# A change to a kernel

A Trainium2 kernel in raw Bass. Each change is traced through the code before it is run; then its result is given, and at the end why.

## The inputs

From the reference program:

~~~python
D_MODEL = 1024
BATCH = 1
SEQ = 512
DEPTH = 2
N_MIX_HEADS = 16
HEAD_DIM = D_MODEL // N_MIX_HEADS
N_HEADS_DIL = 6
DILATED_PAIRS = ((128, 1), (512, 4), (2048, 16))
N_HEADS_DIFF = 4
DIFF_QK_DIM = HEAD_DIM // 2
N_HEADS_SB = 6
D_MIX = (N_HEADS_DIL + N_HEADS_DIFF + N_HEADS_SB) * HEAD_DIM
IN_SIZES = (N_HEADS_DIL * HEAD_DIM,) * 3 + (N_HEADS_DIFF * 2 * DIFF_QK_DIM,) * 2 + (N_HEADS_DIFF * HEAD_DIM,) + (N_HEADS_SB * HEAD_DIM,) * 3
D_IN = sum(IN_SIZES)
D_FF = 2816
Q_BLOCK = 128
NORM_EPS = 1e-6
N_NORMS = 6
D_MIX_2 = D_MODEL
HG_WIDTH = D_MIX_2 // 2
HG_HEAD_DIM = 128
HG_HEADS = HG_WIDTH // HG_HEAD_DIM
HG_CHUNK = 64
NSA_WIDTH = D_MIX_2 - HG_WIDTH
NSA_HEAD_DIM = 64
NSA_HEADS = NSA_WIDTH // NSA_HEAD_DIM
NSA_KV_GROUPS = 2
NSA_HPG = NSA_HEADS // NSA_KV_GROUPS
CMP_BLOCK = 32
CMP_STRIDE = 16
CMP_HIDDEN = 128
SLC_BLOCK = 64
SLC_TOPK = 16
SLC_LOCAL = 2
WINDOW = 512
Q_BLOCK_2 = 64
N_BUCKETS = 32
MAX_DISTANCE = 128
ALPHA = (2.0 * DEPTH) ** 0.25
def setup_inputs(seed=0):
    out = dict(first_inputs(seed))
    for name, value in second_inputs(seed + 1).items():
        if name != "x":
            out[name + "_2"] = value
    return out
def setup_inputs(seed=0):
    import zlib
    import numpy as np
    out = dict(_drawn_inputs(seed))
    spreads = {}
    factors = {'diff_subln_gain': 3.321,
     'hg_lb_param_2': 4.544,
     'hg_norm_w_2': 8.0,
     'cmp_pos_k_2': 64.0,
     'cmp_pos_v_2': 47.011,
     'rel_bias_2': 8.0}
    for name, (base, spread) in spreads.items():
        noise = np.random.default_rng([zlib.crc32(name.encode()), seed]).standard_normal(out[name].shape)
        drawn = base * np.exp(spread * noise) if base else spread * noise
        out[name] = __import__('jax').numpy.asarray(drawn.astype(out[name].dtype))
    for name, factor in factors.items():
        out[name] = (out[name] * factor).astype(out[name].dtype)
    return out
~~~

## The kernel

This version passes the check below. Parts that the changes do not touch are left out, as marked.

~~~python
from contextlib import ExitStack
import math
import numpy as np
import concourse.bass as bass
from concourse import mybir
F32 = mybir.dt.float32
F32R = mybir.dt.float32r
BF16 = mybir.dt.bfloat16
ALU = mybir.AluOpType
ACT = mybir.ActivationFunctionType
AX_X = mybir.AxisListType.X
P = 128
S = 512
NT = S // P
# ... lines 15 to 29 left out
DH = 64
# ... lines 31 to 33 left out
HG = 4
NSA = 8
LEVELS = 7
# ... lines 37 to 40 left out
class Layout:
    def __init__(self, tensor, width):
        self.tensor, self.width, self.at = tensor, width, 0
    def take(self, n):
        a = self.at
        self.at += n
        assert self.at <= self.width, (self.at, self.width)
        return self.tensor[:, a:self.at]
def triangle(a):
    return [0, 512, 896, 1152][a]
def build(nc, t):
    ctx = ExitStack()
    with ctx:
        bank = [ctx.enter_context(nc.psum_tensor(f"bank{i}", [P, 512], F32)) for i in range(8)]
        base = -(-nc.sbuf_base // 64) * 64
        def at(name, floats, shape, dt=F32):
            n = int(np.prod(shape[1:])) * (2 if dt == BF16 else 4)
            assert base + 4 * floats + n <= nc.sbuf_usable_end, name
            return nc.alloc_sbuf_tensor_at(name, shape, dt, offset=base + 4 * floats)
        xT = at("xT", 0, [P, KD, S])
        yT = at("yT", 4096, [P, KD, S])
        hH = at("hH", 8192, [P, KD, S], F32R)
        hL = at("hL", 12288, [P, KD, S], F32R)
        ring = at("ring", 16384, [P, NSLOT, WIDE])
        wH = at("wH", 18432, [P, NSLOT, WIDE], F32R)
        wL = at("wL", 20480, [P, NSLOT, WIDE], F32R)
        work = at("work", 22528, [P, 3072])
        small = at("small", 25600, [P, 512])
        mats = at("mats", 26112, [P, 7, P])
        matsb = at("matsb", 27008, [P, 2, P], BF16)
        M = 27136
        guH = at("guH", M, [P, KF, S], F32R)
        guL = at("guL", M + KF * S, [P, KF, S], F32R)
        early = at("early", 8192, [P, KD, S])
        spareH = at("spareH", M + (2 * KF - 4) * S, [P, WIDE], F32R)
        spareL = at("spareL", M + (2 * KF - 2) * S, [P, WIDE], F32R)
        gfull = at("gfull", M + 2 * KF * S, [P, 2, S])
        MW = ((nc.sbuf_usable_end - base) // 4 - M - S) // 16 * 16
        spH = at("spH", M + 16 * S, [P, 2, 1280], F32R)
        spL = at("spL", M + 16 * S + 2560, [P, 2, 1280], F32R)
        negR = at("negR", M + MW - 2 * P, [P, 2, P], F32R)
        acc = at("acc", M + MW, [P, S])[:, :]
        mix = at("mix", M, [P, MW])
        projT = mix[:, 0:16 * S].rearrange("p (c s) -> p c s", c=16)
        nsem = {}
        def sem(name):
            nsem[name] = ctx.enter_context(nc.semaphore(name))
            return nsem[name]
# ... lines 89 to 128 left out
        o_ready = sem("o_ready")
        o_taken = sem("o_taken")
        z_ready = sem("z_ready")
        z_abs = sem("z_abs")
        z_exp = sem("z_exp")
        z_ln = sem("z_ln")
        z_sp = sem("z_sp")
        z_cum = sem("z_cum")
        z_parts = sem("z_parts")
        z_w = sem("z_w")
        z_pv = sem("z_pv")
        d_sq = sem("d_sq")
        d_sum = sem("d_sum")
        d_rs = sem("d_rs")
        d_out = sem("d_out")
        y_done = sem("y_done")
        tile_done = sem("tile_done")
        early_out = sem("early_out")
        c_ready = sem("c_ready")
        w_in1 = sem("w_in1")
        win = sem("win")
        c_hid = sem("c_hid")
        c_act = sem("c_act")
        c_out = sem("c_out")
        c_done = sem("c_done")
        c_norm = sem("c_norm")
        c_zero = sem("c_zero")
        c_half = sem("c_half")
        c_turn = sem("c_turn")
        c_back = sem("c_back")
        f_act = sem("f_act")
        f_dve = sem("f_dve")
        k_turn = sem("k_turn")
        k_back = sem("k_back")
        suf_ready = sem("suf_ready")
        suf_exp = sem("suf_exp")
        kd_ready = sem("kd_ready")
        dec_ready = sem("dec_ready")
        dec_exp = sem("dec_exp")
        q_dec = sem("q_dec")
# ... lines 169 to 175 stand in the diff
        hsq = sem("hsq")
        hsum = sem("hsum")
        hrs = sem("hrs")
        hout = sem("hout")
        hmix = sem("hmix")
        silu_g = sem("silu_g")
        gate_ready = sem("gate_ready")
        sc = Layout(work, 3072)
        sq = sc.take(2 * S).rearrange("p (b s) -> p b s", b=2)
        lnv = sc.take(S)
        rs = sc.take(S)
        tmp = sc.take(2 * S).rearrange("p (b s) -> p b s", b=2)
        gnext = small[:, 344:352]
        rlog = small[:, 340:344]
        rcol = small[:, 336:340]
        NEG1, MEAN, HEAD_MEAN, NEG_FROM, IDENT, AFTER, MASK = range(7)
        onesD, blk64, negL, ident, negones = (mats[:, i, :] for i in (MEAN, HEAD_MEAN, NEG_FROM, IDENT, NEG1))
        def slot_sem(eng, n, i=0, per=0):
            eng.wait_ge(slot_in[n % NSLOT], i * (16 * per // NSLOT) + 16 * (n // NSLOT + 1))
        def landed(eng, n, i=0, per=0):
            eng.wait_ge(w_lo, i * per + (n + 1))
        spares = set()
        def parts_of(n, per=0):
            if per == 0 and n in spares:
                return spareH[:, :], spareL[:, :]
            return wH[:, n % NSLOT, :], wL[:, n % NSLOT, :]
        def product(eng, out, n, c0, c1, hi, lo, first, last, per=0):
            a, b = (v[:, c0:c1] for v in parts_of(n, per))
            eng.matmul(out, a, hi, start=first, stop=False)
            eng.matmul(out, a, lo, start=False, stop=False)
            return eng.matmul(out, b, hi, start=False, stop=last)
        def load(eng, n, src, width, i=0, per=0):
            if per or n >= NSLOT:
                eng.wait_ge(w_lo, i * per + (n - NSLOT + 1))
            eng.dma_start(ring[:, n % NSLOT, 0:width], src).then_inc(slot_in[n % NSLOT], 16)
        def stream(eng, layer, arr, first, count, n0, width):
            def src(k):
                return arr[bass.ds(layer, 1), bass.ds(k, 1), :, 0:width].rearrange("a b p n -> (a b p) n")
            loops = count // NSLOT
# ... lines 215 to 226 left out
        def hi(eng, n, width=WIDE, i=0, per=0):
# ... lines 228 to 233 left out
        def lo(eng, n, width=WIDE, i=0, per=0):
# ... lines 235 to 247 left out
        def add_squares(eng, r, m, i=0, per=0):
# ... lines 249 to 257 left out
            eng.tensor_tensor(acc, acc, sq[:, m % 2, :], ALU.add).then_inc(sq_used, 1)
        def sum_x_squares(eng, p):
            eng.wait_ge(xsq_ready, 8 * p + 8)
            eng.tensor_reduce(acc, yT[:, :, :].rearrange("p c s -> p s c"), AX_X, ALU.add).then_inc(xsq_summed, 1)
# ... lines 262 to 267 left out
        def pe_stat_in(eng, p, columns=False):
# ... lines 269 to 274 left out
        def act_root(eng, q, eps, on=6):
# ... lines 276 to 294 left out
        def rest(eng, h0, m, gains):
# ... lines 296 to 298 left out
            else:
                eng.scalar_tensor_tensor(hL[:, m, :], xT[:, m, :], gains[:, m:m + 1], hH[:, m, :],
                                         ALU.mult, ALU.subtract).then_inc(h_ready, 1)
        def scaled(eng, n, m, g):
            if n + m >= 2:
                eng.wait_ge(x_ready, n + m - 1)
            eng.scalar_tensor_tensor(tmp[:, m % 2, :], yT[:, m, :], g[:, m:m + 1], rs,
                                     ALU.mult, ALU.mult).then_inc(t_ready, 1)
        def moved(eng, n, m, b):
            eng.wait_ge(t_ready, n + m + 1)
            if b is None:
                eng.tensor_tensor(xT[:, m, :], xT[:, m, :], tmp[:, m % 2, :], ALU.add).then_inc(x_ready, 1)
            else:
                eng.tensor_scalar(xT[:, m, :], tmp[:, m % 2, :], b[:, m:m + 1], None, ALU.add).then_inc(x_ready, 1)
        def dve_post(eng, q, n, g, h0=None, gains=None, b=None):
# ... lines 314 to 322 left out
        def pair_of(eng, n, h0, banks=(0, 2)):
# ... lines 324 to 331 left out
        def pe_ffn(eng, c, n0, h0, free, stat=None):
# ... lines 333 to 381 left out
        def act_y(eng, r, n1, per_tile, m, i=0, per=0):
# ... lines 383 to 385 left out
        def dve_y(eng, r, m, i=0, per=0):
# ... lines 387 to 395 left out
        def act_silu(eng, c, n0, stat=None):
# ... lines 397 to 451 left out
        def dve_ffn(eng, c, n0, scaled):
            steps = 3 if scaled else 2
            with eng.Fori(0, KF // 2) as i:
                for k in range(2):
# ... lines 456 to 458 left out
                    if scaled:
                        eng.wait_ge(slots_done, i * 4 + (n0 + 2 * k + 1))
                        eng.tensor_tensor(tmp[:, k, :], bank[k][:, :], rs, ALU.mult).then_inc(g_scaled, 1)
                    eng.wait_ge(slots_done, i * 4 + (n0 + 2 * k + 2))
                    if scaled:
                        eng.tensor_tensor(full, up, rs, ALU.mult).then_inc(gsteps, 1)
# ... lines 465 to 468 left out
                    eng.tensor_tensor(full, tmp[:, k, :], up, ALU.mult).then_inc(gsteps, 1)
# ... lines 470 to 478 left out
        def pe_proj_T(eng, n0, a, z, banks, h0=None, stat=None):
# ... lines 480 to 498 left out
        def dve_proj_T(eng, j):
            eng.wait_ge(slots_done, (n_in + j if j < T_FIRST else late_slot(j - T_FIRST)) + 1)
            p = T_ORDER[j]
            eng.scalar_tensor_tensor(projT[:, p, :], bank[j % 3 if j < T_FIRST else 6][:, :], T_SCALES[p], rs,
                                     ALU.mult, ALU.mult).then_inc(tp_free, 1)
        def pe_late(eng, half):
            s, part = divmod(half, 2)
# ... lines 506 to 523 left out
        def pe_proj_N(eng, n0, banks, w=512, per=(2, 2, 2, 2), taken=None):
# ... lines 525 to 540 left out
        def dve_proj_N(eng, n0, banks, dst, w=512, slots=4, scale=None):
            eng.wait_ge(slots_done, n0 + slots)
            for b in range(NT):
                if scale is None:
                    eng.tensor_copy(dst[:, b, :], bank[banks[b]][:, 0:w]).then_inc(vp_free, 1)
                else:
                    eng.tensor_scalar(dst[:, b, :], bank[banks[b]][:, 0:w], scale[:, b:b + 1], None,
                                      ALU.mult).then_inc(vp_free, 1)
        V1 = yT[:, :, :].rearrange("p c s -> p (c s)").rearrange("p (b n) -> p b n", b=NT)
        sc = Layout(mix, MW)
# ... lines 551 to 581 left out
        def pe_soft(eng):
# ... lines 583 to 627 left out
            for u in range(len(units) + LAG + 1):
# ... lines 629 to 638 left out
                for half in late_halves(u):
                    pe_late(eng, half)
            mean_square(1)
            z_pair(eng, 0, (1, 3, 2))
        def dve_soft(eng):
            def post(u):
# ... lines 645 to 650 left out
                if n == 4:
                    for g in range(2):
                        second = prob[c + 2 + g][:, 0:w]
                        eng.tensor_scalar(second, second, stat[:, 34 + c + g:35 + c + g], negcol,
                                          ALU.mult, ALU.mult).then_inc(p_second, 1)
                for g in range(2):
                    mine, r = prob[c + g][:, 0:w], stat[:, 32 + c + g:33 + c + g]
                    if n == 4:
                        eng.wait_ge(p_second, 2 * (u - NT * DIL // 2) + g + 1)
                        eng.scalar_tensor_tensor(mine, mine, r, prob[c + 2 + g][:, 0:w],
                                                 ALU.mult, ALU.add).then_inc(p_norm, 1)
                    else:
                        eng.tensor_scalar(mine, mine, r, None, ALU.mult).then_inc(p_norm, 1)
            def take(pair):
                b = bank[HEADS_OUT][:, :]
                if pair < DIL // 2:
                    eng.wait_ge(o_hi, pair + 1)
                    eng.tensor_tensor(OUT_L[pair], b, OUT_H[pair], ALU.subtract).then_inc(o_taken, 1)
                else:
                    n = pair - DIL // 2
                    eng.wait_ge(d_rs, 2 * n + 2)
                    eng.scalar_tensor_tensor(dfull[:, n, :], b, subg, lnv, ALU.mult, ALU.mult).then_inc(o_taken, 1)
            for u in range(len(units) + LAG + 2):
# ... lines 674 to 677 left out
                if u < len(units):
                    pair, i = units[u]
                    w = (i + 1) * P
                    for k in range(first_map[u], len(maps)):
# ... lines 682 to 687 left out
                        eng.tensor_tensor_reduce(prob[k % PR][:, 0:w], bank[k % 4][:, 0:w],
                                                 tab1[:, 2 * pair + g, S - w:S], 1.0, 3.0e38, ALU.add, ALU.min,
# ... lines 690 to 702 left out
            def take(pair):
                eng.wait_ge(o_ready, pair + 1)
                b = bank[HEADS_OUT][:, :]
                if pair < DIL // 2:
                    eng.activation(OUT_H[pair], b, ACT.Copy).then_inc(o_hi, 1)
                else:
                    if pair > DIL // 2:
                        eng.wait_ge(d_sum, pair - DIL // 2)
                    eng.activation(dsq, b, ACT.Square).then_inc(d_sq, 1)
# ... lines 712 to 749 left out
        def z_pair(eng, pair, parts=(0, 1, 3, 2)):
# ... lines 751 to 800 left out
        def dve_stick(eng):
            def take(pair):
                eng.wait_ge(o_hi, DIL // 2 + pair + 1)
                eng.tensor_tensor(OUT_L[5 + pair], bank[7][:, :], OUT_H[5 + pair],
                                  ALU.subtract).then_inc(o_taken, 1)
            def softplus(h, a):
                c0, c1 = zcols(a, a * P, S)
                sp = softp[:, h % 2, triangle(a):triangle(a) + c1 - c0]
                eng.scalar_tensor_tensor(sp, zb(h, a)[:, c0:c1], 0.0, sp, ALU.max, ALU.add).then_inc(z_sp, 1)
# ... lines 810 to 849 left out
            def take(pair):
                eng.wait_ge(z_pv, 2 * pair + 2)
                eng.activation(OUT_H[5 + pair], bank[7][:, :], ACT.Copy).then_inc(o_hi, 1)
# ... lines 853 to 871 left out
        def pe_tile(eng, out, n0, per, m, made, parts_h, parts_l, qs=None):
            for q in range(per) if qs is None else qs:
                slot, pos = divmod(m * per + q, 8)
# ... lines 875 to 887 left out
        def pe_early1(eng, m, qs=None):
# ... lines 889 to 909 left out
        def dve_out1(eng):
            eng.wait_ge(early_out, KD)
            for m in range(KD):
                eng.wait_ge(*tile_end(n_out + A1, B1, m, KD - 1))
                eng.tensor_tensor(yT[:, m, :], bank[4 + m % 2][:, :], early[:, m, :], ALU.add).then_inc(y_done, 1)
# ... lines 915 to 931 left out
        def start_layer(block):
            names = sorted(nsem, key=lambda name: nsem[name].num)
            cuts = [0] + [names.index([n for n in names if n in found][k]) for k in (3, 6, 9)] + [len(names)]
            def clear(eng, quarter):
                mine = names[cuts[quarter]:cuts[quarter + 1]]
                first = 0
                for k in range(1, len(mine) + 1):
                    if k == len(mine) or nsem[mine[k]].num != nsem[mine[k - 1]].num + 1:
                        eng.sem_clear(range(nsem[mine[first]].num, nsem[mine[k - 1]].num + 1))
                        first = k
                for name in mine:
# ... lines 943 to 958 left out
        spares.add(2)
# ... lines 960 to 1030 left out
        with nc.Fori(0, DEPTH) as layer:
            with nc.Block() as block:
# ... lines 1033 to 1085 left out
                def _(dve):
                    sum_x_squares(dve, 0)
                    dve.wait_ge(par_in, 64)
                    dve.tensor_scalar(ghalf, gcol, 0.5, None, ALU.mult).then_inc(seq, 1)
                    dve.tensor_tensor(lamprod, lam_in[:, 0:64].rearrange("p (a n) -> p a n", a=2),
                                      lam_in[:, 64:128].rearrange("p (a n) -> p a n", a=2), ALU.mult).then_inc(seq, 1)
                    dve.wait_ge(seq, 2)
                    dve.tensor_reduce(lamtmp[:, 0:2], lamprod, AX_X, ALU.add).then_inc(seq, 1)
                    dve.tensor_scalar(subg, subg, small[:, 99:100], None, ALU.mult).then_inc(seq, 1)
# ... lines 1095 to 1099 left out
                    dve_post(dve, 1, 0, ghalf[:, 8:16], 8, gcol[:, 16:24])
                    sum_x_squares(dve, 1)
                    dve.wait_ge(rs_ready, 3)
                    for j in range(T_FIRST):
                        dve_proj_T(dve, j)
                    dve.wait_ge(r_steps, 2)
                    dve_proj_N(dve, n_in + T_FIRST, V_BANKS[0], V1[:, :, 0:512], scale=rcol)
                    dve_proj_N(dve, n_in + T_FIRST + 4, V_BANKS[1], V1[:, :, 512:1024], scale=rcol)
                    dve.wait_ge(par_ready, 1)
                    dve.tensor_tensor(lamtmp[:, 4:5], lamtmp[:, 3:4], lamtmp[:, 2:3], ALU.subtract).then_inc(seq, 1)
                    dve.wait_ge(seq, 5)
                    dve.tensor_scalar(negcol, lamtmp[:, 4:5], lam_in[:, 128:129], None, ALU.subtract).then_inc(seq, 1)
                    dve.wait_ge(seq, 6)
                    dve.wait_ge(tab_in, 16)
                    dve_soft(dve)
                    dve_stick(dve)
                    dve_out1(dve)
                    dve_post(dve, 3, 8, gcol[:, 24:32], 16, gcol[:, 32:40])
                    sum_x_squares(dve, 2)
                    dve.wait_ge(rs_ready, 5)
                    dve_ffn(dve, 1, n_ffn1, True)
                    dve_ys(dve, 2)
                    dve_post(dve, 5, 16, ghalf[:, 40:48], 24, gnext)
                @block.gpsimd
                def _(pool):
                    pool_ffn(pool, n_ffn0)
                    los(pool, n_in + 2, n_out + 2)
                    pool_diff(pool)
                    los(pool, n_out + 2, n_ffn1 + 2)
                    pool_ffn(pool, n_ffn1)
                    lo(pool, n_next + 2)
            with nc.Block() as block:
                start_layer(block)
        HQ, HGT, NQ, KCM, VCM, KSL, KWI = 0, 4, 8, 12, 13, 14, 15
        yflat = yT[:, :, :].rearrange("p c s -> p (c s)")
        sc = Layout(mix, MW)
        sc.take(16 * S)
        forget_at = sc.at
        LF = sc.take(2048).rearrange("p (b n) -> p b n", b=NT)
        HV = sc.take(2048).rearrange("p (b n) -> p b n", b=NT)
# ... lines 1140 to 1146 stand in the diff
        g1, b1, g2, b2 = (small[:, 8 * n:8 * n + 8] for n in range(4))
        flags = sc.take(4)
        vg = sc.take(NT * VG).rearrange("p (b n) -> p b n", b=NT)
        gate = sc.take(NT * 24).rearrange("p (b n) -> p b n", b=NT)
        chid = sc.take(128).rearrange("p (k n) -> p k n", k=2)
        kcmp = sc.take(32)
        vcmp = sc.take(128)
        valid = sc.take(1)
        both_at = sc.at
        winK = sc.take(32 * NCMP).rearrange("p (i n) -> p i n", i=16)
        winV = sc.take(32 * NCMP).rearrange("p (i n) -> p i n", i=16)
        w1k = yflat[:, 0:2048].rearrange("p (i n) -> p i n", i=16)
        w1v = yflat[:, 2048:4096].rearrange("p (i n) -> p i n", i=16)
        sc.at = both_at
        kN = sc.take(2048).rearrange("p (b n) -> p b n", b=NT)
        kT = sc.take(2048).rearrange("p (h s) -> p h s", h=HG)
# ... lines 1163 to 1169 stand in the diff
        T2 = mix[:, t_at + 2048:t_at + 4096].rearrange("p (b n) -> p b n", b=NT)
        logA, logB = kT[:, 0, :], kT[:, 1, :]
        lbp0, lbp1 = T2[:, 2, :], T2[:, 3, :]
        E = yflat[:, 0:2048].rearrange("p (r n) -> p r n", r=2)
        QI = yflat[:, 3584:4096].rearrange("p (r s) -> p r s", r=4)
        KDE = yflat[:, 2048:3584].rearrange("p (b n) -> p b n", b=3)
        def wide(v):
            return v.unsqueeze(1).broadcast_to([P, NT, 512])
        def step(ins, count):
            ins.then_inc(count, 1)
        def dve_forget(eng):
            eng.wait_ge(slots_done, n_in2 + 3)
            step(eng.tensor_tensor(T1[:, 0, :], lbp1, lbp0, ALU.subtract), f_dve)
            dve_windows(eng, 1)
            eng.wait_ge(f_act, 3)
            step(eng.scalar_tensor_tensor(T1[:, 1, :], T1[:, 0, :], 0.0, T1[:, 1, :], ALU.max, ALU.add), f_dve)
            eng.wait_ge(f_dve, 2)
            step(eng.tensor_scalar(logB, T1[:, 1, :], flags[:, 1:2], None, ALU.mult), f_dve)
            step(eng.tensor_tensor(T1[:, 2, :], T1[:, 0, :], T1[:, 1, :], ALU.subtract), f_dve)
            eng.wait_ge(f_dve, 4)
            step(eng.tensor_scalar(logA, T1[:, 2, :], flags[:, 0:1], flags[:, 2:3], ALU.mult, ALU.add), f_dve)
            eng.wait_ge(f_dve, 5)
        def dve_forget_gates(eng):
            eng.wait_ge(f_act, 6)
            step(eng.scalar_tensor_tensor(T2, LF, 0.0, T1, ALU.min, ALU.subtract), f_dve)
            eng.wait_ge(f_dve, 6)
            step(eng.tensor_tensor(T2, T2, wide(logB), ALU.add), f_dve)
            eng.wait_ge(f_dve, 7)
            eng.wait_ge(c_hid, 1)
            step(eng.tensor_tensor(kN, T2, LF, ALU.subtract), f_dve)
            step(eng.tensor_tensor(T1, wide(logA), T2, ALU.subtract), f_dve)
            eng.wait_ge(f_dve, 9)
            step(eng.tensor_tensor(LF, wide(logA), T2, ALU.max), f_dve)
        def dve_forget_last(eng):
            eng.wait_ge(f_act, 10)
            eng.wait_ge(f_dve, 10)
            step(eng.tensor_tensor(LF, LF, T1, ALU.add), f_dve)
        def act_forget(eng, n):
            if n in (1, 2, 4, 5, 9):
                eng.wait_ge(f_act, n)
# ... lines 1210 to 1234 left out
        def dve_windows(eng, kind):
            if kind == 0:
                eng.wait_ge(tp_free, 2)
            for dst, j, pos_ in ((winK, KCM, posk), (winV, VCM, posv))[kind:kind + 1]:
                for g in range(2):
                    lo = g * DH
                    src = projT[lo:lo + DH, j, :].rearrange("p (n i) -> p i n", i=16)
                    for odd in range(2):
                        out = dst[odd * DH:(odd + 1) * DH, :, g * NCMP:(g + 1) * NCMP]
                        for half in range(2):
                            at_pos = pos_[lo:lo + DH, 16 * half + odd:16 * half + odd + 15:2]
                            eng.tensor_tensor(out[:, 8 * half:8 * half + 8, :],
                                              src[:, odd:odd + 15:2, half:half + NCMP],
                                              at_pos.unsqueeze(2).broadcast_to([DH, 8, NCMP]),
                                              ALU.add).then_inc(win, 1)
# ... lines 1250 to 1291 left out
        def pe_turn(eng, j, kcs=range(KD)):
# ... lines 1293 to 1305 left out
                for b in range(NT):
                    mm = eng.transpose(bank[K_BANKS[h]][:, b * P:(b + 1) * P], kN[:, b, h * P:(h + 1) * P], ident)
                mm.then_inc(k_turn, 1)
        def pe_hgrn_suffix(eng):
            eng.wait_ge(f_dve, 11)
            eng.wait_ge(c_done, 5)
            eng.wait_ge(tp_free, 9)
            eng.wait_ge(span_in, 16)
            for b in range(3):
                eng.matmul(bank[SUF_BANKS[b]][:, :], mats[:, AFTER, :], LF[:, b, :],
                           start=True, stop=True).then_inc(suf_ready, 1)
        def act_hgrn_turn(eng):
            for h in range(HG):
                eng.wait_ge(k_turn, h + 1)
                if h == 0:
                    eng.wait_ge(f_dve, 10)
                eng.activation(kT[:, h, :], bank[K_BANKS[h]][:, :], ACT.Copy).then_inc(k_back, 1)
        def act_hgrn_suffix(eng):
            for b in range(3):
                eng.wait_ge(suf_ready, b + 1)
                eng.activation(KDE[:, b, :], bank[SUF_BANKS[b]][:, :], ACT.Exp).then_inc(suf_exp, 1)
        def dve_hgrn_keys(eng):
            for b in range(3):
                eng.wait_ge(suf_exp, b + 1)
                eng.tensor_tensor(KDE[:, b, :], KDE[:, b, :], kN[:, b, :], ALU.mult).then_inc(kd_ready, 1)
        HU = HG * NT
        def pe_hgrn(eng):
            eng.wait_ge(suf_exp, 3)
            eng.wait_ge(kd_ready, 3)
            eng.wait_ge(vp_free, 8)
            def decays(u):
                h, b = divmod(u, NT)
                if u:
                    eng.wait_ge(dec_exp, 2 * u)
                for half in range(2):
                    mm = eng.matmul(bank[half][:, :], LF[:, b, h * P:(h + 1) * P],
                                    span[:, half * 512:half * 512 + 512], start=True, stop=True)
                mm.then_inc(dec_ready, 1)
            def scores(u):
                h, b = divmod(u, NT)
# ... lines 1346 to 1352 stand in the diff
                eng.matmul(bank[3][:, 3 * P:4 * P], kT[:, h, b * P:(b + 1) * P],
                           projT[:, HQ + h, b * P:(b + 1) * P], start=True, stop=True,
                           skip_group_check=True).then_inc(a_ready, 1)
            def mean_square(h):
                eng.wait_ge(hsq, h + 1)
                eng.wait_ge(st_ready, min(3 * h + 6, 12))
                if h == HG - 1:
                    eng.wait_ge(hrs, 2 * h - 1)
                eng.matmul(bank[7][:, :], onesD, sq[:, h % 2, :], start=True, stop=True).then_inc(hsum, 1)
            def update(u):
                h, b = divmod(u, NT)
                if b == NT - 1:
                    return
                if b == 0 and h >= 2:
                    eng.wait_ge(hrs, 2 * h - 3)
                n = 3 * h + b
                if n:
                    eng.wait_ge(st_ready, n)
                eng.matmul(bank[7][:, 0:P], KDE[:, b, h * P:(h + 1) * P], HV[:, b, h * P:(h + 1) * P],
# ... lines 1372 to 1378 stand in the diff
                mm = eng.matmul(o, HV[:, b, h * P:(h + 1) * P], scs[:, u % 2, :], start=True,
                                stop=(b == 0), skip_group_check=True)
                if b:
                    n = 3 * h + b - 1
                    eng.wait_ge(st_ready, n + 1)
                    mm = eng.matmul(o, ST[:, n % 4, :], QI[:, u % 4, :], start=False, stop=True,
                                    skip_group_check=True)
                mm.then_inc(ho_ready, 1)
            decays(0)
            for u in range(HU + 2):
                if u < HU:
                    if u + 1 < HU:
                        decays(u + 1)
                    scores(u)
                    if u >= 7 and u % NT == NT - 1:
                        mean_square(u // NT - 1)
                    update(u)
                if 1 <= u <= HU:
                    output(u - 1)
                if u < 2 * LATE2:
                    pe_turn(eng, T2_EARLY + u // 2, range(4 * (u % 2), 4 * (u % 2) + 4))
            mean_square(HG - 1)
        LATE2 = 16 - T2_EARLY
        def late2_done(u):
            return u // 2 - 1 if u % 2 == 0 and 1 <= u // 2 <= LATE2 else None
        def act_hgrn(eng):
            for u in range(HU + 4):
                if u < HU:
                    eng.wait_ge(dec_ready, u + 1)
                    if u >= 2:
                        eng.wait_ge(q_dec, 2 * u - 2)
                        eng.wait_ge(k_dec, u - 1)
                        eng.wait_ge(st_ready, (u - 1) // NT * 3 + min((u - 1) % NT, 3))
                    for half in range(2):
                        eng.activation(E[:, u % 2, half * 512:half * 512 + 512], bank[half][:, :],
                                       ACT.Exp).then_inc(dec_exp, 1)
                if u >= 2 and (u - 2) % NT == NT - 1 and u - 2 < HU:
                    h = (u - 2) // NT
                    eng.wait_ge(ho_ready, 4 * (h + 1))
                    eng.activation(sq[:, h % 2, :], bank[4 + h % 2][:, :], ACT.Square).then_inc(hsq, 1)
                if late2_done(u) is not None:
                    act_turn(eng, T2_EARLY + late2_done(u))
                    n = n_in2 + T2_SLOT[T2_EARLY + late2_done(u)] + 2
                    hi(eng, n, width(n))
                if (u >= 8 and u % NT == 0) or u == HU + NT - 1:
                    h = min(u // NT - 2, HG - 1) if u < HU + NT - 1 else HG - 1
                    eng.wait_ge(hsum, h + 1)
                    eng.activation(lnv, bank[7][:, :], ACT.Ln, bias=EPS_RMS, scale=D / P).then_inc(hrs, 1)
                    eng.wait_ge(hrs, 2 * h + 1)
                    if h:
                        eng.wait_ge(hout, h)
# ... lines 1430 to 1435 stand in the diff
                eng.wait_ge(dec_exp, 2 * u + 2)
                if u >= 2:
                    eng.wait_ge(a_ready, u - 1)
                if u >= 4:
                    eng.wait_ge(ho_ready, u - 3)
# ... lines 1441 to 1453 stand in the diff
                if u < HU:
                    h, b = divmod(u, NT)
# ... lines 1456 to 1466 stand in the diff
                        if n >= 4:
                            eng.wait_ge(ho_ready, (n - 4) // 3 * NT + (n - 4) % 3 + 2)
                        if b == 0:
                            eng.tensor_copy(ST[:, n % 4, :], bank[7][:, 0:P]).then_inc(st_ready, 1)
                        else:
                            eng.wait_ge(st_ready, n)
# ... lines 1473 to 1493 stand in the diff
                    eng.wait_ge(hout, h + 1)
                    eng.wait_ge(silu_g, 4)
                    eng.tensor_tensor(full, tmp[:, h % 2, :], full, ALU.mult).then_inc(hmix, 1)
                elif part == 1:
                    eng.wait_ge(hmix, 3 * h + 1)
                    eng.tensor_copy(guH[:, HQ + h, :], full).then_inc(hmix, 1)
                else:
                    eng.wait_ge(hmix, 3 * h + 2)
# ... lines 1502 to 1508 stand in the diff
                if u >= 9 and (u - 9) % NT < 3:
                    gated((u - 9) // NT, (u - 9) % NT)
            for u in range(HU, HU + 8):
                if (u - 9) % NT < 3:
                    gated((u - 9) // NT, (u - 9) % NT)
        sc.at = both_at
        pslot = [sc.take(4 * S).rearrange("p (w g s) -> p w g s", w=2, g=2) for _ in range(2)]
        pslot.append(mix[:, span_at:span_at + 4 * S].rearrange("p (w g s) -> p w g s", w=2, g=2))
        probS = sc.take(4096)
        probC = projT[:, KCM:KCM + 2, :]
        pslot_c = sc.take(4 * P).rearrange("p (r m n) -> p r m n", r=2, m=2)
        st3 = sc.take(64)
        least, sums, recip = ([st3[:, 6 * (3 * k + r):6 * (3 * k + r) + 6] for r in range(3)] for k in range(3))
        pT = [probS.rearrange("p (w j s) -> p w j s", w=2, j=NT), yflat.rearrange("p (w j s) -> p w j s", w=2, j=NT)]
        NU = 4 * NT
        CMP, SLC, WIN = range(3)
        MADE = ((CMP, 0), (SLC, 1), (CMP, 1), (SLC, 0), (WIN, 1), (WIN, 0))
        READ = ((SLC, 1), (CMP, 0), (CMP, 1), (SLC, 0), (WIN, 1), (WIN, 0))
        WRITTEN = (2, 3, 3, 4, 5, 6)
        FREED = (3, 1, 3, 4, 5, 6)
        def cw(i):
            return 8 * i + 7
        def cmp_slot(u, g):
            hp, i = divmod(u, NT)
            at = 64 * (i % 2) + 32 * g
            return pslot_c[:, hp % 2, i // 2, at:at + cw(i)]
        def score_bank(w, g, m):
            if w == CMP:
                return bank[4][:, 64 * g:64 * g + m]
            return bank[2 * (w - 1) + g][:, 0:m]
        def pe_nsa(eng):
            eng.wait_ge(hout, 4)
            eng.wait_ge(tp_free, 16)
            def scores(u):
                hp, i = divmod(u, NT)
                n = (i + 1) * P
                for o, (w, g) in enumerate(MADE):
                    lo = g * DH
                    keys = (kcmp[lo:lo + DH, 0:cw(i)], projT[lo:lo + DH, KSL, 0:n], projT[lo:lo + DH, KWI, 0:n])[w]
# ... lines 1548 to 1551 left out
                    eng.matmul(score_bank(w, g, cw(i) if w == CMP else n), projT[lo:lo + DH, NQ + hp, i * P:(i + 1) * P],
                               keys, start=True, stop=True).then_inc(s_ready, 1)
# ... lines 1554 to 1572 left out
                eng.wait_ge(c_back, hp + 1)
                o = bank[7]
                for w in range(2):
                    for j in range(NT):
                        for g in range(2):
                            lo = g * DH
                            eng.matmul(o[lo:lo + DH, j * P:S], vg[:, j, w * P + lo:w * P + lo + DH],
                                       pT[g][:, w, j, j * P:S], start=(w == 0 and j == 0), stop=False,
                                       skip_group_check=True)
                for i in (0, 2, 1, 3):
                    if i == 1:
                        mm.then_inc(c_half, 1)
                        eng.wait_ge(c_half, hp + 1)
                    for g in range(2):
                        lo, row = g * DH, 64 * (i % 2) + 32 * g
                        mm = eng.matmul(o[lo:lo + DH, i * P:(i + 1) * P], vcmp[row:row + cw(i), 0:DH],
                                        probC[row:row + cw(i), hp % 2, i // 2 * P:(i // 2 + 1) * P], start=False,
                                        stop=(i == NT - 1), skip_group_check=True)
                mm.then_inc(o_ready, 1)
            scores(0)
            scores(1)
            for u in range(NU):
                if u + 2 < NU:
                    scores(u + 2)
                turn(u, SLC)
                if u and u % NT == 0:
                    pv(u // NT - 1)
                turn(u, WIN)
                if u % NT == NT - 1:
                    turn_cmp(u // NT)
            pv(NSA // 2 - 1)
        def dve_gates(eng):
            eng.wait_ge(gate_ready, 1)
            g2d = gate.rearrange("p b n -> p (b n)")
            eng.tensor_scalar(g2d, g2d, 1.0, None, ALU.add).then_inc(p_rec, 1)
            eng.wait_ge(p_rec, 1)
            eng.reciprocal(g2d, g2d).then_inc(p_rec, 1)
            eng.wait_ge(p_rec, 2)
            eng.tensor_scalar(gate[:, 0, 0:8], gate[:, 0, 0:8], valid, None, ALU.mult).then_inc(p_rec, 1)
            eng.wait_ge(p_rec, 3)
# ... lines 1613 to 1619 stand in the diff
                eng.wait_ge(p_exp, 6 * u + 6)
                eng.reciprocal(recip[r], sums[r]).then_inc(p_rec, 1)
                eng.wait_ge(p_rec, 2 * u + 4)
                eng.tensor_tensor(recip[r].rearrange("p (g w) -> p g w", g=2), recip[r].rearrange("p (g w) -> p g w", g=2),
                                  gate[:, i, :].rearrange("p (w g h) -> p g w h", w=3, g=2)[:, :, :, hp],
                                  ALU.mult).then_inc(p_rec, 1)
                eng.wait_ge(p_rec, 2 * u + 5)
                at = 64 * (i % 2)
                both = pslot_c[:, hp % 2, i // 2, at:at + 64].rearrange("p (g n) -> p g n", g=2)[:, :, 0:cw(i)]
                eng.tensor_tensor(both, both, recip[r].rearrange("p (g w) -> p g w", g=2)[:, :, 0:1]
                                  .broadcast_to([P, 2, cw(i)]), ALU.mult).then_inc(c_norm, 1)
                for w in (SLC, WIN):
                    for g in range(2):
                        mine = pslot[r][:, w - 1, g, 0:n]
                        eng.tensor_scalar(mine, mine, recip[r][:, 3 * g + w:3 * g + w + 1], None,
                                          ALU.mult).then_inc(p_norm, 1)
            def back_cmp(hp):
                eng.wait_ge(c_turn, hp + 1)
                if hp >= 2:
                    eng.wait_ge(o_ready, hp - 1)
                eng.tensor_copy(probC[:, hp % 2, 0:2 * P], bank[7][:, 0:2 * P]).then_inc(c_back, 1)
            def take(hp):
                eng.wait_ge(o_hi, hp + 1)
                eng.tensor_tensor(hL[:, HG + hp, :], bank[7][:, :], hH[:, HG + hp, :], ALU.subtract).then_inc(o_taken, 1)
            for u in range(NU + 2):
                if u < NU:
                    hp, i = divmod(u, NT)
                    n, r = (i + 1) * P, u % 3
                    c0 = S - P - i * P + CMP_END
                    for o, (w, g) in enumerate(READ):
                        h = hp + 4 * g
                        m = cw(i) if w == CMP else n
                        bias = tab2[:, h, c0:c0 + 16 * (m - 1) + 1:16] if w == CMP else tab2[:, h, S - n:S]
                        out = cmp_slot(u, g) if w == CMP else pslot[r][:, w - 1, g, 0:m]
                        eng.wait_ge(s_ready, 6 * u + WRITTEN[o])
                        if w == CMP:
                            if hp >= 2:
                                eng.wait_ge(c_turn, hp - 1)
                        elif u >= 3:
                            eng.wait_ge(p_turn, 4 * (u - 3) + 2 * (w - 1) + g + 1)
                        eng.tensor_tensor_reduce(out, score_bank(w, g, m), bias, 1.0, 3.0e38,
                                                 ALU.add, ALU.min, least[r][:, 3 * g + w:3 * g + w + 1]).then_inc(p_max, 1)
# ... lines 1662 to 1668 left out
        def act_nsa(eng):
            def back(u):
                hp, i = divmod(u, NT)
# ... lines 1672 to 1679 left out
            def take(hp):
                eng.wait_ge(o_ready, hp + 1)
                eng.activation(hH[:, HG + hp, :], bank[7][:, :], ACT.Copy).then_inc(o_hi, 1)
# ... lines 1683 to 1696 left out
        def dve_sum(eng, q, n1, per_tile, m, i=0, per=0):
# ... lines 1698 to 1702 left out
            eng.scalar_tensor_tensor(y, x, ALPHA, bank[4 + m % 2][:, :], ALU.mult, ALU.add).then_inc(y_done, 1)
        def add_output(eng, q, m, i=0, per=0):
# ... lines 1705 to 1710 left out
            eng.tensor_tensor(acc, acc, y, ALU.add).then_inc(acc_steps, 1)
# ... lines 1712 to 1737 left out
        with nc.Fori(0, DEPTH) as layer:
            with nc.Block() as block:
                @block.sync
                def _(sp):
# ... lines 1742 to 1751 left out
                    sp.dma_start(mix[:, span_at:span_at + 2048], t["table2"]).then_inc(span_in, 16)
# ... lines 1753 to 1756 left out
                    sp.wait_ge(ho_ready, HU)
# ... lines 1758 to 1878 left out
def constants():
# ... lines 1880 to 1883 left out
    mult = np.where((dist >= 0) & (count > 0), count, 1)
    dil = [np.where((dist >= 0) & (count > 0), sl * dist - np.log(mult), BIG) for sl in alibi(DIL)]
# ... lines 1886 to 1920 left out
def laid_out(x, norm_gains, w_ffn_gate, w_ffn_up, w_ffn_down, w_in, w_out, diff_lambda, diff_subln_gain, **second):
# ... lines 1922 to 1942 left out
    a["lam"] = np.broadcast_to(np.concatenate([lam, tail], 2), (DEPTH, P, 129))
    gain = np.concatenate([diff_subln_gain] * 2, 1)[:, :, None]
    keep = np.broadcast_to(np.array([1.0 - i for i in init], np.float32).reshape(DEPTH, 1, 1), (DEPTH, P, 1))
# ... lines 1946 to 1951 left out
def bucket(n):
    exact = 16
    nf = np.maximum(n, 1).astype(np.float32)
    large = exact + (np.log(nf / np.float32(exact)) / np.float32(math.log(128 / exact)) * np.float32(16)).astype(np.int32)
    return np.where(n < exact, np.maximum(n, 0), np.minimum(large, 31))
def constants_2():
# ... lines 1958 to 1965 left out
    for l in range(LEVELS):
        half = (P // 2) >> l
        mid = u // (2 * half) * (2 * half) + half
        right = u >= mid
        span[:, l] = np.where(right, (s >= mid) & (s <= u), (s > u) & (s < mid))
        mask[:, l] = right & (s // (2 * half) == u // (2 * half)) & (s < mid)
# ... lines 1972 to 1974 left out
def laid_out_2(a, w_in_2, hg_lb_param_2, hg_norm_w_2, cmp_pos_k_2, cmp_w1_k_2, cmp_w2_k_2, cmp_pos_v_2,
# ... lines 1976 to 2004 left out
    a["flags"] = np.broadcast_to(np.array([[[0, 0, -BIG, 0]], [[1, -1, 0, 0]]], np.float32), (DEPTH, P, 4))
    a["lbp"] = np.broadcast_to(hg_lb_param_2.reshape(1, 1, DEPTH * 512), (DEPTH, P, DEPTH * 512))
# ... lines 2007 to 2020 left out
~~~

## The check

Each version is built for the chip and then run in the instruction-level simulator with its race detector on. The run must end, and the outputs must be finite and agree with the reference within bounds. A version can fail by a data race, a semaphore race, a deadlock, NaN or inf, wrong values, a read of memory that it has not written, or a refusal by the build. The simulator fills memory that was never written with NaN and refuses most reads of bytes that still belong to an earlier tile.

## Change 1, to the kernel above

~~~diff
--- before.py
+++ after.py
@@ -169,7 +169,6 @@
         k_dec = sem("k_dec")
         a_ready = sem("a_ready")
         a_mask = sem("a_mask")
-        a_sum = sem("a_sum")
         u_ready = sem("u_ready")
         st_ready = sem("st_ready")
         ho_ready = sem("ho_ready")
@@ -1140,7 +1139,8 @@
         tab2 = mix[:, forget_at:forget_at + NSA * S].rearrange("p (h s) -> p h s", h=NSA)
         span_at = sc.at
         span = sc.take(1024)
-        lmask = sc.take(1024)
+        level_at = sc.take(1024)
+        levels = at("levels", M + span_at + 1024, [P, 1024], mybir.dt.int32)
         par = sc.take(64 + 128 + 1)
         posk, posv, w2k, w2v = par[:, 0:32], par[:, 32:64], par[:, 64:128], par[:, 128:192]
         gwcol = par[:, 192:193]
@@ -1163,7 +1163,7 @@
         t_at = sc.at
         QR = sc.take(2 * LEVELS * P).rearrange("p (r l s) -> p r l s", r=2, l=LEVELS)
         KL = sc.take(1792).rearrange("p (r l s) -> p r l s", r=2, l=LEVELS)
-        AM = sc.take(1024)
+        sc.take(1024)
         scs = sc.take(256).rearrange("p (r s) -> p r s", r=2)
         ST = sc.take(512).rearrange("p (r s) -> p r s", r=4)
         T1 = mix[:, t_at:t_at + 2048].rearrange("p (b n) -> p b n", b=NT)
@@ -1346,7 +1346,7 @@
                 eng.wait_ge(q_dec, 2 * u + 2)
                 eng.wait_ge(k_dec, u + 1)
                 if u:
-                    eng.wait_ge(a_mask, 2 * u)
+                    eng.wait_ge(a_mask, 8 * u)
                 for l in range(LEVELS):
                     eng.matmul(bank[2 + l // 4][:, (l % 4) * P:(l % 4 + 1) * P], KL[:, u % 2, l, :],
                                QR[:, u % 2, l, :], start=True, stop=True, skip_group_check=True)
@@ -1372,7 +1372,7 @@
                            start=True, stop=True).then_inc(u_ready, 1)
             def output(u):
                 h, b = divmod(u, NT)
-                eng.wait_ge(a_sum, u + 1)
+                eng.wait_ge(a_mask, 8 * u + 8)
                 if b == 0 and h >= 2:
                     eng.wait_ge(hout, h - 1)
                 o = bank[4 + h % 2][:, b * P:(b + 1) * P]
@@ -1430,6 +1430,11 @@
                     eng.activation(rs, lnv, ACT.Exp, scale=-0.5).then_inc(hrs, 1)
         def dve_hgrn(eng):
             eng.wait_ge(k_back, 4)
+            def keys(u):
+                h, b = divmod(u, NT)
+                eng.tensor_tensor(KL[:, u % 2, :, :], E[:, u % 2, 0:LEVELS * P].rearrange("p (l s) -> p l s", l=LEVELS),
+                                  kT[:, h, b * P:(b + 1) * P].unsqueeze(1).broadcast_to([P, LEVELS, P]),
+                                  ALU.mult).then_inc(k_dec, 1)
             def queries(u):
                 h, b = divmod(u, NT)
                 q = projT[:, HQ + h, b * P:(b + 1) * P]
@@ -1441,13 +1446,16 @@
                 eng.tensor_tensor(QR[:, u % 2, :, :], E[:, u % 2, 0:LEVELS * P].rearrange("p (l s) -> p l s", l=LEVELS),
                                   q.unsqueeze(1).broadcast_to([P, LEVELS, P]), ALU.mult).then_inc(q_dec, 1)
                 eng.tensor_tensor(QI[:, u % 4, :], E[:, u % 2, LEVELS * P:8 * P], q, ALU.mult).then_inc(q_dec, 1)
+                keys(u)
             def head_out(h):
                 eng.wait_ge(hrs, 2 * h + 2)
                 if h >= 2:
                     eng.wait_ge(hmix, 3 * (h - 2) + 1)
                 eng.scalar_tensor_tensor(tmp[:, h % 2, :], bank[4 + h % 2][:, :], gwcol, rs,
                                          ALU.mult, ALU.mult).then_inc(hout, 1)
+            eng.memset(scs[:, :, :], 0.0).then_inc(c_zero, 1)
             queries(0)
+            eng.wait_ge(c_zero, 1)
             for u in range(HU + 1):
                 if u >= 8 and u % NT == 0:
                     head_out(u // NT - 2)
@@ -1456,11 +1464,15 @@
                     if u + 1 < HU:
                         queries(u + 1)
                     eng.wait_ge(a_ready, u + 1)
-                    if u:
-                        eng.wait_ge(a_sum, u)
-                    for half in range(2):
-                        eng.tensor_tensor(AM[:, half * 512:half * 512 + 512], bank[2 + half][:, :],
-                                          lmask[:, half * 512:half * 512 + 512], ALU.mult).then_inc(a_mask, 1)
+                    if u >= 2:
+                        eng.wait_ge(ho_ready, u - 1)
+                    for l in range(8):
+                        at = (l % 4) * P
+                        of, mine, into = (bank[2 + l // 4][:, at:at + P], levels[:, l * P:(l + 1) * P], scs[:, u % 2, :])
+                        if l < LEVELS:
+                            of, mine, into = (v.rearrange("p (n t h) -> p n t h", t=2, h=P // 2 >> l)[:, :, 1, :]
+                                              for v in (of, mine, into))
+                        eng.copy_predicated(into, mine, of).then_inc(a_mask, 1)
                     if b < NT - 1:
                         n = 3 * h + b
                         eng.wait_ge(u_ready, n + 1)
@@ -1473,21 +1485,8 @@
                             eng.scalar_tensor_tensor(ST[:, n % 4, :], ST[:, (n - 1) % 4, :],
                                                      E[:, u % 2, 1023:1024], bank[7][:, 0:P],
                                                      ALU.mult, ALU.add).then_inc(st_ready, 1)
-                    eng.wait_ge(a_mask, 2 * u + 2)
-                    if u >= 2:
-                        eng.wait_ge(ho_ready, u - 1)
-                    eng.tensor_reduce(scs[:, u % 2, :], AM.rearrange("p (l s) -> p s l", l=8), AX_X,
-                                      ALU.add).then_inc(a_sum, 1)
             head_out(HG - 1)
         def pool_hgrn(eng):
-            def keys(u):
-                h, b = divmod(u, NT)
-                eng.wait_ge(dec_exp, 2 * u + 2)
-                if u >= 2:
-                    eng.wait_ge(a_ready, u - 1)
-                eng.tensor_tensor(KL[:, u % 2, :, :], E[:, u % 2, 0:LEVELS * P].rearrange("p (l s) -> p l s", l=LEVELS),
-                                  kT[:, h, b * P:(b + 1) * P].unsqueeze(1).broadcast_to([P, LEVELS, P]),
-                                  ALU.mult).then_inc(k_dec, 1)
             def gated(h, part):
                 full = projT[:, HGT + h, :]
                 if part == 0:
@@ -1502,7 +1501,6 @@
                     eng.tensor_tensor(guH[:, HGT + h, :], full, guH[:, HQ + h, :], ALU.subtract).then_inc(hmix, 1)
             eng.wait_ge(k_back, 4)
             for u in range(HU):
-                keys(u)
                 if late2_done(u) is not None:
                     n = n_in2 + T2_SLOT[T2_EARLY + late2_done(u)] + 2
                     lo(eng, n, width(n))
@@ -1613,7 +1611,7 @@
         def dve_nsa(eng):
             eng.wait_ge(tab_in, 16)
             eng.memset(pslot_c[:, :, :, :], 0.0).then_inc(c_zero, 1)
-            eng.wait_ge(c_zero, 1)
+            eng.wait_ge(c_zero, 2)
             def post(u):
                 hp, i = divmod(u, NT)
                 n, r = (i + 1) * P, u % 3
~~~

### Trace

1. The hunks, in order.
 - Semaphore `a_sum` is removed.
 - `lmask` becomes the unused slice `level_at`, plus `levels`, an int32 `at(...)` tensor at float offset `M + span_at + 1024`.
 - `AM` loses its name; its 1024 floats stay reserved.
 - PE `scores(u)` waits `a_mask` for `8 * u` instead of `2 * u`.
 - PE `output(u)` waits `a_mask` for `8 * u + 8` instead of `a_sum`.
 - DVE gets `keys(u)` (writes `KL`, increments `k_dec`), called from `queries`.
 - DVE memsets `scs` with `c_zero`, and waits for it after `queries(0)`.
 - Multiply by mask plus reduce becomes eight `copy_predicated` from banks 2 and 3 into `scs[:, u % 2, :]`, each incrementing `a_mask`.
 - Pool loses `keys`.
 - `dve_nsa` waits `c_zero` for 2.

2. Does `levels` name the bytes that are loaded? `mix` starts at `M`, so `mix[:, span_at + 1024 : span_at + 2048]` is the same 4096 bytes per partition as `levels`. The load is `sp.dma_start(mix[:, span_at:span_at + 2048], t["table2"]).then_inc(span_in, 16)`. DVE has no printed wait on `span_in`, but `pe_hgrn_suffix` waits `span_in` for 16, and DVE waits `a_ready`, which comes from later PE work. The bytes are fp32 masks: 1.0 is a nonzero int32 and 0.0 is zero. The view is sound. The name `at` is assigned inside `dve_hgrn`, which makes it local there; the builder function is not called in that function.

3. Do the column choices match the masks? `constants_2` sets `half = (P // 2) >> l` and `right = u >= mid`. The rearrange with `h=P // 2 >> l` and index `t = 1` takes exactly the right halves.
 - l=0: n=1, h=64, columns 64..127.
 - l=1: n=2, h=32, columns 32..63 and 96..127.
 - l=6: n=64, h=1, the odd columns.
 - l=7: all 128 columns, from `bank[3][:, 384:512]`.
 For s < u exactly one level has the bit set. The l=7 mask is in left-out lines; the old sum used it the same way. Elements with s > u stay at the memset zero. As the masks do not vary with u, a reused slot has the same elements overwritten. The values agree with the old sum.

4. Are the operands legal? `bank` is the single PSUM tensor input, `levels` is in SBUF, and all start at partition 0. The Trainium skill's Vector engine page lets only one tensor input come from PSUM and names `CopyPredicated` among the back end's checked instructions for start partitions; both are satisfied. The access patterns have at most two free dimensions.

5. Can `scs` hold another buffer's data? Relative to `t_at`: `QR` 0..1792, `KL` 1792..3584, the reserved gap 3584..4608, `scs` 4608..4864, `ST` 4864..5376. `T2` ends at 4096, so it does not reach `scs`. In the later phase `pslot_c` is 4096..4608 and `st3` 4608..4672, the latter on `scs`. DVE first writes `st3` after `head_out(3)`, which waits `hrs` for 8; that follows `hsum`, which follows `hsq`, which waits `ho_ready` for 16. The last PE read of `scs` is finished.

6. Does moving `keys` lose a wait? The Pool version waited `dec_exp` for 2u+2 and `a_ready` for u-1 when u >= 2. `queries(u)` has both lines ahead of the call. `kT` is covered by `eng.wait_ge(k_back, 4)`. ACT rewrites `E[u % 2]` after `k_dec` u-1, which is `keys(u-2)`. Pool keeps `lo` and `gated`, and `gated` has its own `hout` and `hmix` waits. This closes.

7. Can the loop stall?
 - u=0: DVE does `queries(0)`, `keys(0)`, `queries(1)`, and waits `a_ready` 1. PE has done `decays(0)`, `decays(1)`, `scores(0)` with `q_dec` 2 and `k_dec` 1. DVE issues eight copies, `a_mask` 8. PE at u=1 runs `decays(2)`, then `scores(1)` waits 8, then `output(0)` waits 8.
 - u=7: `scores(7)` waits 56, met by the copies of units 0..6. DVE waits `ho_ready` 6, from `output(5)`, which PE issued in trip 6 before `scores(7)`.
 - u=15: DVE reaches 128; `output(15)` in trip 16 waits 128.
 No cycle forms. Only DVE increments `a_mask`. `c_zero` becomes 1 in `dve_hgrn` and 2 in `dve_nsa`, both DVE, and the second wait asks for 2.

8. Are banks 2 and 3 safe? `scores(u + 1)` waits `8 * (u + 1)`, so all eight reads have finished before PE writes again. `output(u)` reads `scs` after all eight writes. The overwrite of slot u % 2 waits `ho_ready` u-1, which covers the read by `output(u - 2)`.

9. What orders the eight copies among themselves? They issue on one engine with no wait between them, and their destinations overlap. Level 0 writes within columns 64..127 of `scs[:, u % 2, :]`; level 1 within 32..63 and 96..127; level 7 within all 128. Columns 96..127 are named by levels 0 and 1 back to back. Enabled elements are disjoint, but the access patterns share bytes, and a predicated copy must leave old destination bytes in place where the mask is zero. If that is done by reading the destination, level 1 reads what level 0 is still writing.

10. Can DVE issue order close this? The Vector engine page of the Trainium skill describes a DRAIN after each operation, but warns that it does not make a same-engine read-after-write safe and that a tail written by the previous op can be seen stale. It does not say whether a predicated copy reads its destination, nor that two overlapping writes without a wait are ordered for the checker. No semaphore line here orders level l+1 behind level l: `a_mask` is incremented eight times and DVE never waits on it.

11. How does the code around it treat overlap on DVE? The memset of `pslot_c` is followed by a wait on `c_zero` before DVE writes the same bytes: a write after a write. The removed `if u: eng.wait_ge(a_sum, u)` protected DVE's overwrite of `AM` after DVE's own read. `dve_forget_gates` waits `f_dve` 9 before overwriting `LF`, which an earlier DVE step read. The change also waits `c_zero` between memset and first copy. Every printed DVE overlap of this kind carries a wait; the eight copies are the exception, though that shows habit and not proof of need.

12. Weighing. Values, counts, lifetimes, operands and the moved `keys` all hold. The one open access is the chain of copies into overlapping columns of `scs`, met at unit 0 between levels 0 and 1 on any schedule. If the checker accepts queue order for overlapping writes on one engine and treats the predicated copy as write-only, the version passes. Otherwise a data race is reported there. The forecast is a narrow one for the race.

Verdict before the run: it fails with a data race (chance of passing: 46 in 100).

### Result

The version read memory that it had not written, or went out of bounds.

~~~text
RuntimeError: Attempt to read data for sbuf tensor levels_5326 (id: 28) accessed memory that's potentially conflicting with
  - mix_70 (line 59, 
~~~

## Trying a fix

The message refuses a read through `levels_5326` because the bytes conflict with `mix_70`. Its line 59 is the `return nc.alloc_sbuf_tensor_at(...)` inside `at`, which made `mix`; the rest is cut. Change 1 allocates `levels` at `M + span_at + 1024`, but the only printed load writes those bytes as `mix[:, span_at:span_at + 2048]`. The first `copy_predicated` therefore reads through `levels` bytes that `mix` still owns. Step 2 checked addresses, not which tensor owns the bytes. A write through `levels` is needed: DVE converts `level_at` in place, after `span_in`, turning 0.0 and 1.0 into 0 and 1. A separate int32 load on `sp` would need a matching source. Steps 9 to 11 show a second gap in the same lines: eight overlapping writes of `scs` lack waits, so each waits for its predecessor.

~~~diff
--- before.py
+++ after.py
@@ -1456,5 +1456,7 @@
             eng.memset(scs[:, :, :], 0.0).then_inc(c_zero, 1)
             queries(0)
-            eng.wait_ge(c_zero, 1)
+            eng.wait_ge(span_in, 16)
+            eng.tensor_copy(levels[:, :], level_at).then_inc(c_zero, 1)
+            eng.wait_ge(c_zero, 2)
             for u in range(HU + 1):
                 if u >= 8 and u % NT == 0:
@@ -1473,4 +1475,6 @@
                             of, mine, into = (v.rearrange("p (n t h) -> p n t h", t=2, h=P // 2 >> l)[:, :, 1, :]
                                               for v in (of, mine, into))
+                        if l:
+                            eng.wait_ge(a_mask, 8 * u + l)
                         eng.copy_predicated(into, mine, of).then_inc(a_mask, 1)
                     if b < NT - 1:
@@ -1612,5 +1616,5 @@
             eng.wait_ge(tab_in, 16)
             eng.memset(pslot_c[:, :, :, :], 0.0).then_inc(c_zero, 1)
-            eng.wait_ge(c_zero, 2)
+            eng.wait_ge(c_zero, 3)
             def post(u):
                 hp, i = divmod(u, NT)
~~~

The conversion makes `levels` the last writer of its 1024 words before any predicated read, and each layer reloads them through `mix` first. `c_zero` now counts memset, conversion and the later memset, so 2 and 3 match. Waits on `8 * u + l` are met by DVE's own earlier copies and cannot stall. The risks are the in-place write under two names, and predicated-copy operand rules or a later fault that the early stop hid. Chance of passing: 72 in 100.

The patched version passed the check.

The pass confirms that a read through `levels` is accepted once DVE has written those bytes under that name; nothing was run on a chip. It clears the refused read. The masks select the same elements before and after the conversion, so on this point the patch only quiets the check. "A write through `levels` is needed" is too strong: a read under `mix`'s own name also avoids the conflict, though no run shows `copy_predicated` with an fp32 mask. Steps 9 to 11 suspect a second gap and do not show one: no run tested the waits between the copies alone.

## Why change 1 failed

The deciding rule comes from the stated check and the message: most reads of bytes that still belong to another tensor are refused, and equal addresses do not help. Before the change `lmask` was a slice of `mix`, so the load and the multiply used one tensor.

Only the checker objects to this fault. `mix` starts at `M`, so both names reach the same 4096 bytes per partition, and DVE reached them after `a_ready`, behind PE's `span_in` wait.

The trace in hindsight. Step 2 went wrong. It showed that `levels` covers the right bytes, saw that they are loaded as `mix[:, span_at:span_at + 2048]`, and concluded "The view is sound." `at` calls `nc.alloc_sbuf_tensor_at`, which makes a new tensor and not a view. The step never asked under which name the bytes were written.

Step 12 repeated the error in saying that lifetimes and operands all hold, and called the copy chain the one open access. Step 4 has a smaller slip that does not touch the outcome: the limit of one tensor input from PSUM stands in the Trainium skill's PSUM page, not in its Vector engine page.

The refused read is the mask of the very first copy, at unit 0, level 0, ahead of any overlap with level 1. The suspicion in steps 9 to 11 was therefore neither confirmed nor refuted. The patched version waits `8 * u + l` before each level after the first; whether the chain alone would be reported as a race was not run.

To carry over. When a change places a new tensor by offset over an existing buffer to reinterpret its dtype, check that some write is made under the new name before the first read. If the data arrives under the old name, matching addresses do not satisfy this checker; convert the data into the new name first, or read it under the name that owns it.
